# A change to a kernel

A Trainium2 kernel in raw Bass. Each change is traced through the code before it is run; then its result is given, and at the end why.

## The inputs

From the reference program:

~~~python
D_MODEL = 1024
BATCH = 1
SEQ = 256
DEPTH = 1
CTX_LEN = 256
GRID_W = 64
D_MIX = D_MODEL
ATTN_WIDTH = D_MIX // 2
SSM_WIDTH = D_MIX - ATTN_WIDTH
HEAD_DIM = 64
N_Q_HEADS = ATTN_WIDTH // HEAD_DIM
N_KV_HEADS = N_Q_HEADS // 4
KV_WIDTH = N_KV_HEADS * HEAD_DIM
Q_BLOCK = 128
ATTN_SCALE = HEAD_DIM ** -0.5
ROPE_THETA = 10000.0
ROPE_HALF = HEAD_DIM // 2
ROPE_FREQS = ROPE_HALF // 2
SSM_GROUP = 16
N_SSM_GROUPS = SSM_WIDTH // SSM_GROUP
SSM_STATE = 64
N_DIRS = 2
NORM_EPS = 1e-6
Q_END = ATTN_WIDTH
K_END = Q_END + KV_WIDTH
V_END = K_END + KV_WIDTH
GA_END = V_END + ATTN_WIDTH
U_END = GA_END + SSM_WIDTH
IN_WIDTH = U_END + SSM_WIDTH
kernel_name = 'hymba_gqa_s5_diffusion_layer'
~~~

The reference program's inputs, by name, type and shape:

~~~text
x: float32 [1, 256, 1024]
c: float32 [1, 1024]
ctx: float32 [1, 256, 1024]
c_ctx: float32 [1024]
w_ada: float32 [1, 1024, 3072]
b_ada: float32 [1, 3072]
pre_norm: float32 [1, 1024]
post_norm: float32 [1, 1024]
w_in: float32 [1, 1024, 2304]
q_norm: float32 [1, 64]
k_norm: float32 [1, 64]
ssm_lam_re: float32 [1, 2, 32, 64]
ssm_lam_im: float32 [1, 2, 32, 64]
ssm_log_dt: float32 [1, 2, 32]
ssm_b_re: float32 [1, 2, 32, 64, 16]
ssm_b_im: float32 [1, 2, 32, 64, 16]
ssm_c_re: float32 [1, 2, 32, 16, 64]
ssm_c_im: float32 [1, 2, 32, 16, 64]
ssm_d: float32 [1, 32, 16]
w_glu: float32 [1, 512, 512]
b_glu: float32 [1, 512]
w_out: float32 [1, 1024, 1024]
~~~

## The kernel

This version passes the check below. Parts that the changes do not touch are left out, as marked.

~~~python
from contextlib import ExitStack
import concourse.bass as bass
from concourse import mybir
ALU = mybir.AluOpType
ACT = mybir.ActivationFunctionType
F32 = mybir.dt.float32
AX_X = mybir.AxisListType.X
P = 128
D = 1024
KT = D // P
S_LAT = 256
S_CTX = 256
TOK = S_CTX + S_LAT
HD = 64
NH = 8
NKV = 2
KEYT = TOK // P
EPS = 1e-6
G = 32
SP_ = 16
L = 8
NC = S_LAT // L
TAPS = L + 1
SEG = 4
NJ = NC // SEG
ROW = 2 * SEG * 2 * G
GW = G * SP_
SSM_N = 64
Q0, KV0, GA0, U0, GS0 = 0, 512, 768, 1280, 1792
BW = 256
BLK = KT * BW
SLOTS = 5
STREAM = ([("ada", b) for b in (0, 4, 1, 5, 2, 6, 3, 7)]
          + [("u", 0), ("u", 1), ("kv", 0), ("q", 0), ("q", 1), ("ga", 0), ("ga", 1), ("gs", 0), ("gs", 1)]
          + [("ada", 8), ("ada", 9), ("ada", 10), ("ada", 11)]
          + [("T", 0), ("T", 1), ("glu", 0), ("x", 0)]
          + [("out", b) for b in range(4)])
PLACE = {key: n for n, key in enumerate(STREAM)}
def last_reader(n):
    kind, b = STREAM[n]
    if kind == "ada":
        return ("ada", n) if n < 8 else ("gate", b - 8)
    return {"u": ("u", 4 * b + 3), "kv": ("kv", 3), "q": ("q", b), "ga": ("ga", 2 * b + 1),
            "gs": ("gs", 2 * b + 1), "T": ("y", 1), "glu": ("glu", 3)}[kind]
USES = {}
RESULTS = {}
def _results():
    USES.clear()
    RESULTS.clear()
    def put(key, bank):
        USES[bank] = USES.get(bank, 0) + 1
        RESULTS[key] = (bank, USES[bank])
    for b in range(8):
        put(("ada", b), b % 2)
        put(("mT", b), (4, 7)[b % 2])
    for k in range(KT):
        put(("xT", k), 2 + k % 2)
    for n in range(8):
        put(("u", n), n % 2)
        put(("phi", n, 0), 5)
        put(("phi", n, 1), 6)
    for n in range(8):
        put(("UT", n), 2 + n % 2)
    for n in range(8):
        put(("S", n), (4, 7)[n % 2])
    for n in range(4):
        put(("kv", n), n % 2)
    for n in range(2):
        put(("q", n), 5 + n)
    put(("M", 0), 4)
    put(("M", 1), 7)
    put(("M0", 0), 2)
    for n in range(4):
        put(("ga", n), n % 2)
    put(("kT", 0), 3)
    put(("qT", 0), 2)
    put(("qT", 1), 7)
    for n in range(2 * NH):
        put(("sc", n), 4 + n % 3)
        put(("pt", n), 2 + n % 2)
    for n in range(NH // 2):
        put(("o", n), 7)
    for kind, count in (("gs", 4), ("gate", 4), ("gb", 2), ("y", 2), ("yT", 2)):
        for n in range(count):
            put((kind, n), n % 2)
    for n in range(4):
        put(("glu", n), (0, 1, 6, 7)[n])
    for n in range(4):
        put(("out", n), (4, 5, 2, 3)[n])
_results()
BESIDE = [[("gs", 0)], [("gs", 1)], [("gs", 2)], [("gs", 3)], [("gate", n) for n in range(4)],
          [("gb", 0), ("gb", 1)], [("y", 0)], [("y", 1)], [], []]
TWO_PI = 6.283185307179586
PI32 = 3.1415925
INV_2PI = 1.0 / TWO_PI
ROUND = 12582912.0
C1 = 6.28125
C2 = 0.0019350051879882812
C3 = TWO_PI - C1 - C2
MISC = 2
FIRST = {"cc": 2 * KT, "bias": 2 * KT, "pre": KT, "lam": 3 * G}
TABLES = {"quad": P, "id16": SP_, "d": 8, "bglu": 4, "rope": 4 * HD}
def bcast(ap, at, n):
    dims = [list(d) for d in ap.ap]
    dims.insert(at, [0, n])
    return bass.AP(ap.tensor, ap.offset, dims)
def columns(ap, widths):
    views, at = {}, 0
    for name, width in widths.items():
        views[name] = ap[:, at:at + width]
        at += width
    return views
def hymba_layer(nc, x, first_in, ctx_in, w_ada, b_ada_g, post, w_in, qk_norm, bc_in, w_glu, w_out,
                ident_in, tables_in, out):
    kernel_scratch = nc.dram_tensor("toeplitz_rows", [G, SP_, (2 * L - 1) * SP_], F32, kind="Internal")
    rows = kernel_scratch.ap()
    with ExitStack() as stack:
        def sb(name, *shape):
            return stack.enter_context(nc.sbuf_tensor(name, [P, *shape], F32))
        def sem(name):
            return stack.enter_context(nc.semaphore(name))
        ps = stack.enter_context(nc.psum_tensor("ps", [P, 8, 512], F32))
# ... lines 123 to 127 left out
        U = sb("U", G, 2 * NC)
        early = sb("early", 4096)
        qT_mem = sb("qT_mem", NH * S_LAT)
        kT = sb("kT", TOK)
        V = sb("V", KEYT, NKV * HD)
# ... lines 133 to 141 left out
        silu_c = sb("silu_c", KT, 32)
        ssq = sb("ssq", 40)
        rstd = sb("rstd", 40)
        mhalf = sb("mhalf", 32)
        red = sb("red", 8, 2, 2)
        mshift = sb("mshift", KT, 2)
        mgain = sb("mgain", KT, 2)
        nmax = sb("nmax", 2 * NH)
        rsum = sb("rsum", 2 * NH)
        rinv = sb("rinv", 2 * NH)
        first = sb("first", sum(FIRST.values()))
        ccb, bias_ada, pre, lam = columns(first, FIRST).values()
        ccb = ccb.rearrange("p (v k) -> p v k", v=2)
        lam = lam.rearrange("p (i g) -> p i g", i=3)
        tables = sb("tables", sum(TABLES.values()))
        quad, id16, dcol, bglu, ropes = columns(tables, TABLES).values()
        ropes = ropes.rearrange("p (t r d) -> p t r d", t=2, r=2)
        hT = hT_mem[:, :].rearrange("p (k t) -> p k t", k=KT)
        phi = phi_mem[:, :].rearrange("p (g r n) -> p g r n", g=G, r=2)
        S = scan_mem[:, :].rearrange("p (j b s r g) -> p j b s r g", j=NJ, b=2, s=SEG, r=2)
        phiT = scan_mem[:, 0:2048].rearrange("p (b g r t q) -> p b g r t q", b=2, g=4, r=2, t=L)
        vt = scan_mem[:, 2048:4096].rearrange("p (i n) -> p i n", i=4)
        xc = early[:, :].rearrange("p (i d) -> p i d", i=4)
        u_sb = early[:, 0:2048].rearrange("p (g t q) -> p g t q", g=G, t=4)
        neg_c = bc_mem[:, 0:2, :]
        b_blk = early[:, 2048:4096].rearrange("p (r g n) -> p r g n", r=2, g=G)
        raw = early[:, 0:1280].rearrange("p (t n) -> p t n", t=2)
        rot_a = early[:, 1280:1920]
        prob = early[:, 0:2048].rearrange("p (i n) -> p i n", i=4)
        ga = early[:, 2048:3072].rearrange("p (i t) -> p i t", i=4)
        gs = early[:, 3072:4096].rearrange("p (i t) -> p i t", i=4)
        m_ada = V[:, :, :].rearrange("p a b -> p (a b)")[:, 0:512].rearrange("p (b n) -> p b n", b=2)
        w8 = pw
        qT = qT_mem[:, :].rearrange("p (h t) -> p h t", h=NH)
        merged = phi_mem[:, 0:2048].rearrange("p (k t) -> p k t", k=KT)
        hprev = phi_mem[:, 2048:4096].rearrange("p (c r g) -> p c r g", c=NC, r=2)
        PT = phi_mem[:, 4096:8192].rearrange("p (b h k t) -> p b h k t", b=2, h=2, k=KEYT)
        pool_t = pool_mem[:, 0:1024].rearrange("p (i n) -> p i n", i=2)
        m_rows = pool_mem[:, :].rearrange("p (g n) -> p g n", g=8)
        gate_m = bc_mem[:, 0:2, :].rearrange("p a b -> p (a b)")
        post_b = bc_mem[:, 2:4, :].rearrange("p a b -> p (a b)")
        y_sb = hT_mem[:, 0:1024].rearrange("p (t g q) -> p t g q", g=8, t=L)
        yT = hT_mem[:, 1024:2048].rearrange("p (j t c) -> p j t c", j=4, t=L)
        gpost = hT_mem[:, 2048:3072]
        sig = hT_mem[:, 3072:4096].rearrange("p (i t c) -> p i t c", i=4, t=L)
        e_phi = kT[:, :].rearrange("p (t r g) -> p t r g", t=L, r=2)
        prod = bc_mem[:, 0:2, :].rearrange("p c (a g) -> p (c a) g", g=G)
        qsum = kT[:, :].rearrange("p (a g) -> p a g", g=G)
        brow = scan_mem[:, 2048:3072]
        rot_b = scan_mem[:, 3072:3712]
        o_sb = scan_mem[:, 0:2048].rearrange("p (i d) -> p i d", i=2)
        a4 = sb("a4", 4, G)
        a64 = sb("a64", 4, G)
        carry = small[:, 0:4 * SEG - 4, :].rearrange("p (m r) g -> p m r g", r=2)
        skip = sb("skip", 8, SP_)
        sq_junk = sb("sq_junk", HD)
        sq_out = early[:, 0:512]
        slot_loaded = [sem(f"slot_loaded{s}") for s in range(SLOTS)]
        bank_filled = [sem(f"bank_filled{b}") for b in range(8)]
        bank_drained = [sem(f"bank_drained{b}") for b in range(8)]
        first_loaded = sem("first_loaded")
        ident_loaded = sem("ident_loaded")
        xc_loaded = [sem(f"xc_loaded{i}") for i in range(4)]
        bc_loaded = sem("bc_loaded")
        misc_loaded = sem("misc_loaded")
        post_loaded = sem("post_loaded")
        brow_loaded = sem("brow_loaded")
        silu_zeroed = sem("silu_zeroed")
        silu_ready = sem("silu_ready")
        dt_ready = sem("dt_ready")
        damp_ready = sem("damp_ready")
        mag_ready = sem("mag_ready")
        angle_ready = sem("angle_ready")
        trig_ready = sem("trig_ready")
        ssx_ready = sem("ssx_ready")
        rstdx_ready = sem("rstdx_ready")
        xn_ready = sem("xn_ready")
        h_ready = sem("h_ready")
        phiT_ready = sem("phiT_ready")
        epsi_ready = sem("epsi_ready")
        bh_ready = sem("bh_ready")
        pool_consts = sem("pool_consts")
        psi_ready = sem("psi_ready")
        bblk_ready = sem("bblk_ready")
        skip_ready = sem("skip_ready")
        rows_written = sem("rows_written")
        ssqk_ready = sem("ssqk_ready")
        rstdqk_ready = sem("rstdqk_ready")
        w8_ready = sem("w8_ready")
        scan_step = sem("scan_step")
        carry_step = sem("carry_step")
# ... lines 233 to 239 left out
        sig_ready = sem("sig_ready")
        sso_ready = sem("sso_ready")
        sso_sum = sem("sso_sum")
        rstdo_ready = sem("rstdo_ready")
        o_ready = sem("o_ready")
        out_written = sem("out_written")
        dve_step = sem("dve_step")
        act_step = sem("act_step")
        pool_step = sem("pool_step")
        def filled(eng, key):
            bank, use = RESULTS[key]
            eng.wait_ge(bank_filled[bank], use)
            return bank
        def drained(eng, key):
            bank, use = RESULTS[key]
            eng.wait_ge(bank_drained[bank], use)
        def block_of(key):
            return ring[:, PLACE[key] % SLOTS, :]
        def loaded(eng, key):
            n = PLACE[key]
            eng.wait_ge(slot_loaded[n % SLOTS], LOADS[key])
        LOADS = {}
        per_slot = [0] * SLOTS
        for n, key in enumerate(STREAM):
            per_slot[n % SLOTS] += 16 * (L if key[0] == "T" else 1)
            LOADS[key] = per_slot[n % SLOTS]
        block = stack.enter_context(nc.Block())
        @block.sync
        def _(sp):
            def cols(w, c0):
                return w.rearrange("(k p) n -> p k n", p=P)[:, :, c0:c0 + BW]
            sources = {"ada": (w_ada, 0), "u": (w_in, U0), "kv": (w_in, KV0), "q": (w_in, Q0),
                       "ga": (w_in, GA0), "gs": (w_in, GS0), "out": (w_out, 0)}
            sp.dma_start(first[:, :], first_in).then_inc(first_loaded, 16)
            sp.dma_start(ident[:, :], ident_in).then_inc(ident_loaded, 16)
            for i in range(4):
                src = (ctx_in, x)[i // 2]
                sp.dma_start(xc[:, i, :], src[(i % 2) * P:(i % 2 + 1) * P, :]).then_inc(xc_loaded[i], 16)
            for n, key in enumerate(STREAM):
                kind, b = key
                if n == 2:
                    sp.dma_start(bc_mem[:, :, :], bc_in).then_inc(bc_loaded, 16)
                if n >= SLOTS:
                    filled(sp, last_reader(n - SLOTS))
                dst = ring[:, n % SLOTS, :]
                done = slot_loaded[n % SLOTS]
                if kind in sources:
                    w, c0 = sources[kind]
                    sp.dma_start(dst.rearrange("p (k n) -> p k n", k=KT), cols(w, c0 + b * BW)).then_inc(done, 16)
                elif kind == "glu":
                    sp.dma_start(dst.rearrange("p (k n) -> p k n", k=4),
                                 w_glu.rearrange("(k p) n -> p k n", p=P)).then_inc(done, 16)
                elif kind == "x":
                    sp.dma_start(dst.rearrange("p (k n) -> p k n", k=2),
                                 x.rearrange("(k p) n -> p k n", p=P)).then_inc(done, 16)
                else:
                    if b == 0:
                        sp.wait_ge(rows_written, 16 * 12)
                    for t in range(L):
                        src = rows.rearrange("g q n -> q g n")[:, b * 16:b * 16 + 16, (L - 1 - t) * SP_:(2 * L - 1 - t) * SP_]
                        sp.dma_start(dst.rearrange("p (g n) -> p g n", g=16)[t * SP_:(t + 1) * SP_],
                                     src).then_inc(done, 16)
            for t in range(2):
                sp.wait_ge(o_ready, 2 * (t + 1))
                sp.dma_start(out[t * P:(t + 1) * P, :], o_sb[:, t, :]).then_inc(out_written, 16)
            sp.wait_ge(out_written, 32)
        @block.gpsimd
        def _(pool):
            steps = [0]
            def step(ins):
                steps[0] += 1
                ins.then_inc(pool_step, 1)
                return steps[0]
            pool.memset(silu_c[:, :, :], 0.0).then_inc(silu_zeroed, 1)
            pool.memset(mhalf[:, :], -0.5).then_inc(pool_consts, 1)
            pool.memset(bh[:, :, GW:GW + SP_], 0.0).then_inc(pool_consts, 1)
            pool.memset(pw[:, 0, 0, :], 1.0).then_inc(pool_consts, 1)
            pool.memset(pw[:, 0, 1, :], 0.0).then_inc(pool_consts, 1)
            pool.memset(qT[:, :, :], 0.0).then_inc(qT_zeroed, 1)
            def rsqrt(n0, n1, ready, count):
                s = step(pool.tensor_scalar(rstd[:, n0:n1], ssq[:, n0:n1], 1.0 / count, EPS, ALU.mult, ALU.add))
                pool.wait_ge(pool_step, s)
                pool.tensor_tensor(rstd[:, n0:n1], rstd[:, n0:n1], mhalf[:, 0:n1 - n0], ALU.pow).then_inc(ready, 1)
            pool.wait_ge(pool_consts, 4)
            for half in range(2):
                pool.wait_ge(ssx_ready, 2 * half + 2)
                rsqrt(2 * half, 2 * half + 2, rstdx_ready, D)
            pool.wait_ge(bc_loaded, 16)
            pool.wait_ge(epsi_ready, 2)
            pool.wait_ge(bh_ready, 1)
            s = step(pool.tensor_scalar(neg_c[:, :, :], bc_mem[:, 2:4, :], -1.0, 0.0, ALU.mult, ALU.add))
            pool.wait_ge(pool_step, s)
            def cmat(ap, g0):
                return bcast(ap[:, g0 * SP_:(g0 + 4) * SP_].rearrange("p (g q) -> p g q", g=4), 2, L)
            def power(r, g0):
                return bcast(e_psi[:, :, r, g0:g0 + 4].rearrange("p t g -> p g t"), 3, SP_)
            def spread_b():
                filled(pool, ("xT", KT - 1))
                s = step(pool.memset(b_blk[:, :, :, :], 0.0))
                pool.wait_ge(pool_step, s)
                for r in range(2):
                    for d in range(2):
                        pool.tensor_copy(b_blk[d * 64:(d + 1) * 64, r, :, d * SP_:(d + 1) * SP_],
                                         bh[d * 64:(d + 1) * 64, r, 0:GW].rearrange("p (g q) -> p g q", g=G))\
                            .then_inc(bblk_ready, 1)
                        pool.wait_ge(bblk_ready, 2 * r + d + 1)
            added = [0, 0]
            for g0 in range(0, G, 4):
# ... lines 348 to 357 left out
                for r in range(2):
                    pool.wait_ge(pool_step, made[r])
                    added[r] = step(pool.tensor_tensor(out_[r], out_[r], tmp[r], ALU.add))
            step(pool.tensor_copy(psi[:, 0, :, 0, :], bc_mem[:, 2, :].rearrange("p (g q) -> p g q", g=G)))
            pool.wait_ge(pool_step, steps[0])
# ... lines 363 to 370 left out
            for key in (("M", 0), ("M", 1), ("M0", 0)):
                drained(pool, key)
            for j in range(4):
                for p0, c0, c1, r0 in ((0, 0, SP_, L - 1), (0, SP_, L * SP_, L), (SP_, 2 * SP_, TAPS * SP_, 0)):
                    dst = rows.rearrange("g q n -> q g n")[:, j * 8:j * 8 + 8, r0 * SP_:r0 * SP_ + c1 - c0]
                    pool.dma_start(dst, m_rows[32 * j + p0:32 * j + p0 + SP_, :, c0:c1]).then_inc(rows_written, 16)
            pool.wait_ge(hprev_ready, 8)
            pool.dma_start(brow[0:1, :], b_ada_g).then_inc(brow_loaded, 16)
            for t in range(2):
                pool.wait_ge(sso_sum, t + 1)
                rsqrt(36 + t, 37 + t, rstdo_ready, D)
        @block.scalar
        def _(act):
            def load(dst, src, s):
                act.dma_start(dst, src).then_inc(s, 16)
            load(tables[:, :], tables_in, misc_loaded)
            load(gains[:, :, :], bass.AP(qk_norm.tensor, qk_norm.offset, [[0, P], [HD, 2], [1, HD]]), misc_loaded)
# ... lines 388 to 395 left out
            for i in range(4):
                act.wait_ge(xc_loaded[i], 16)
                if i:
                    act.wait_ge(ssx_ready, i)
                act.activation(phi_mem[:, 0:1024], xc[:, i, :], ACT.Square, accum_out=ssq[:, i:i + 1]).then_inc(ssx_ready, 1)
            def copy_xT(k):
                bank = filled(act, ("xT", k))
                act.activation(hT[:, k, :], ps[:, bank, :], ACT.Copy).then_inc(bank_drained[bank], 1)
            def copy_ada(b):
                bank = filled(act, ("ada", b))
                if b >= 2:
                    filled(act, ("mT", b - 2))
                act.activation(m_ada[:, b % 2, :], ps[:, bank, 0:BW], ACT.Copy).then_inc(bank_drained[bank], 1)
            def copy_phi(n):
                for h in range(2):
                    bank = filled(act, ("phi", n, h))
                    act.activation(phi[:, 4 * n + 2 * h:4 * n + 2 * h + 2, :, :].rearrange("p g r n -> p (g r n)"),
                                   ps[:, bank, :], ACT.Copy).then_inc(bank_drained[bank], 1)
# ... lines 414 to 444 left out
            def act_chain(ins):
                chain[0] += 1
                ins.then_inc(act_step, 1)
                act.wait_ge(act_step, chain[0])
            for n in range(4):
                bank = filled(act, ("kv", n))
                dst = kc_raw[:, n, :] if n < 2 else raw[:, n - 2, 512:640]
                act_chain(act.activation(dst, ps[:, bank, 0:P], ACT.Copy))
                act.activation(V[:, n, :], ps[:, bank, P:2 * P], ACT.Copy).then_inc(bank_drained[bank], 1)
            for t in range(2):
                bank = filled(act, ("q", t))
                act.activation(raw[:, t, 0:512], ps[:, bank, :], ACT.Copy).then_inc(bank_drained[bank], 1)
            for t in range(2):
                drained(act, ("q", t))
                for h in range(10):
                    act_chain(act.activation(sq_junk[:, :], raw[:, t, h * HD:(h + 1) * HD], ACT.Square,
                                             accum_out=ssq[:, 4 + 10 * t + h:5 + 10 * t + h]))
                act.activation(sq_junk[:, :], kc_raw[:, t, 0:HD], ACT.Square,
                               accum_out=ssq[:, 24 + 2 * t:25 + 2 * t]).then_inc(ssqk_ready, 1)
                act.wait_ge(ssqk_ready, 2 * t + 1)
                act.activation(sq_junk[:, :], kc_raw[:, t, HD:2 * HD], ACT.Square,
                               accum_out=ssq[:, 25 + 2 * t:26 + 2 * t]).then_inc(ssqk_ready, 1)
                act.wait_ge(ssqk_ready, 2 * t + 2)
            for h in range(2):
# ... lines 469 to 477 left out
            for t in range(2):
                bank = filled(act, ("qT", t))
                for half in range(2):
                    rows_ = slice(64 * half, 64 * half + 64)
                    ins = act.activation(qT[rows_, 4 * half:4 * half + 4, t * P:(t + 1) * P],
# ... lines 483 to 487 left out
            def copy_pt(n):
                bank = filled(act, ("pt", n))
                h, t = n // 2, n % 2
                if h >= 4:
                    act.wait_ge(bank_filled[7], RESULTS[("o", h // 2 - 2)][1])
                act.activation(PT[:, (h // 2) % 2, h % 2, :, t * P:(t + 1) * P],
                               ps[:, bank, :].rearrange("p (k t) -> p k t", k=KEYT), ACT.Copy).then_inc(bank_drained[bank], 1)
# ... lines 495 to 530 left out
            for n in range(4):
                bank = filled(act, ("out", n))
                if n:
                    act.wait_ge(sso_ready, n)
                act.activation(sq_out[:, :], ps[:, bank, :], ACT.Square, accum_out=ssq[:, 28 + n:29 + n]).then_inc(sso_ready, 1)
        @block.vector
        def _(dve):
            steps = [0]
            def step(ins):
                steps[0] += 1
                ins.then_inc(dve_step, 1)
                return steps[0]
            def settle(s=None):
                dve.wait_ge(dve_step, steps[0] if s is None else s)
# ... lines 545 to 577 left out
            settle()
            ts(sm(9), sm(7), -1.0, TWO_PI / 4, ALU.mult, ALU.add).then_inc(angle_ready, 1)
            step(tt(sm(12), lr, lr, ALU.mult))
            step(tt(sm(13), li, li, ALU.mult))
# ... lines 582 to 604 left out
            for i in range(4):
                dve.wait_ge(rstdx_ready, i // 2 + 1)
                ts(xc[:, i, :], xc[:, i, :], rstd[:, i:i + 1], None, ALU.mult).then_inc(xn_ready, 1)
            dve.wait_ge(pool_consts, 4)
            def double(tab, n):
                m = min(n, tab.shape[1] - 1 - n)
                t4 = [vt[:, i, 0:m * G].rearrange("p (e g) -> p e g", g=G) for i in range(4)]
                cmul(tab[:, n + 1:n + 1 + m, 0, :], tab[:, n + 1:n + 1 + m, 1, :], tab[:, 1:1 + m, 0, :], tab[:, 1:1 + m, 1, :],
                     bcast(tab[:, n, 0, :], 1, m), bcast(tab[:, n, 1, :], 1, m), t4)
                settle()
# ... lines 615 to 621 left out
            def gq(ap):
                return ap.rearrange("p (g q) -> p g q", g=G)
            def phi_batch(n):
# ... lines 625 to 640 left out
                settle(s2)
                tt(o[:, :, 1], t[2], t[3], ALU.add).then_inc(phiT_ready, 1)
                dve.wait_ge(phiT_ready, 2 * n + 2)
            def ada_reduce(n):
                b = STREAM[n][1]
                bank = filled(dve, ("mT", n))
                dve.tensor_reduce(red[:, b, :, :], ps[:, bank, 0:2 * P].rearrange("p (f j v) -> p f v j", f=2, j=4)[:, :, 0:2, :],
                                  AX_X, ALU.add).then_inc(bank_drained[bank], 1)
            def modulate(pair):
                bank, use = RESULTS[("mT", 2 * pair + 1)]
                dve.wait_ge(bank_drained[bank], use)
                f = slice(2 * pair, 2 * pair + 2)
                step(tt(mshift[:, f, :], red[:, pair, :, :], bcast(bias_ada[:, f], 2, 2), ALU.add))
                step(tt(mgain[:, f, :], red[:, 4 + pair, :, :],
                        bcast(bias_ada[:, 8 + 2 * pair:10 + 2 * pair], 2, 2), ALU.add))
                settle()
                step(stt(mgain[:, f, :], mgain[:, f, :], 1.0, bcast(pre[:, f], 2, 2), ALU.add, ALU.mult))
                settle()
                for k in (2 * pair, 2 * pair + 1):
                    drained(dve, ("xT", k))
                    for v, c0 in ((1, 0), (0, S_CTX)):
                        o = hT[:, k, c0:c0 + 256]
                        ts(o, o, mgain[:, k, v:v + 1], mshift[:, k, v:v + 1], ALU.mult, ALU.add).then_inc(h_ready, 1)
            def discretise_b():
                tmp = [vt[:, i, :].rearrange("p (g q) -> p g q", g=G) for i in range(4)]
                dve.wait_ge(bc_loaded, 16)
                cmul(gq(bh[:, 0, 0:GW]), gq(bh[:, 1, 0:GW]), bcast(sm(20), 2, SP_), bcast(sm(21), 2, SP_),
                     gq(bc_mem[:, 0, :]), gq(bc_mem[:, 1, :]), tmp, last=bh_ready)
                dve.wait_ge(bh_ready, 1)
# ... lines 670 to 680 left out
            def as_matrix(m, re, im):
                step(dve.tensor_copy(m[:, 0, :], re))
                step(dve.tensor_copy(m[:, 2, :], im))
                step(ts(m[:, 1, :], im, -1.0, None, ALU.mult))
                settle()
# ... lines 686 to 692 left out
            for n in range(8):
                drained(dve, ("S", n))
            dve.wait_ge(psi_ready, 1)
            nb = 2 * SEG
            def chunk(mat, b, prev, here, out_, signal, done):
                p_, q_ = prod[:, 0:4 * b, :], qsum[:, 0:2 * b, :]
                matv = bcast(mat[:, :, :].rearrange("p (o k) g -> p o (k g)", o=2), 1, b)
                pk = p_.rearrange("p (b k) g -> p k b g", k=2)
                tt(p_.rearrange("p (b o k) g -> p b o (k g)", b=b, o=2), matv,
                   bcast(prev.rearrange("p (b n) -> p b n", b=b), 2, 2), ALU.mult).then_inc(signal, 1)
                dve.wait_ge(signal, done + 1)
                tt(q_, pk[:, 0], pk[:, 1], ALU.add).then_inc(signal, 1)
                dve.wait_ge(signal, done + 2)
                tt(out_, here, q_.rearrange("p b g -> p (b g)"), ALU.add).then_inc(signal, 1)
            chunk(a4, nb, scan_mem[:, 0:ROW], scan_mem[:, ROW:2 * ROW], scan_mem[:, ROW:2 * ROW], scan_step, 0)
            with dve.Fori(1, NJ - 1) as j:
# ... lines 709 to 725 left out
            for r in range(2):
# ... lines 727 to 729 left out
                settle()
                step(tt(t1, t1, t2, ALU.subtract if r == 0 else ALU.add))
                settle()
                for d, j_first, j_rest, order in ((0, 0, slice(1, NJ), slice(None)),
                                                  (1, NJ - 1, slice(NJ - 2, None, -1), slice(None, None, -1))):
                    h = slice(64 * d, 64 * d + 64)
                    dve.tensor_copy(hp[h, j_first, order, r, :], t1[h, 0]).then_inc(hprev_ready, 1)
                    tt(hp[h, j_rest, order, r, :], t1[h, 1:NJ], S[h, 0:NJ - 1, 1, :, r, :], ALU.add).then_inc(hprev_ready, 1)
                dve.wait_ge(hprev_ready, 4 * (r + 1))
            bank = filled(dve, ("M0", 0))
            dve.wait_ge(skip_ready, 1)
            tt(m_rows[:, :, 0:SP_], ps[:, bank, 0:8 * SP_].rearrange("p (g n) -> p g n", g=8), skip[:, :, :], ALU.add)\
                .then_inc(bank_drained[bank], 1)
            dve.wait_ge(misc_loaded, 16 * MISC)
# ... lines 744 to 746 left out
            for t in range(2):
                k3 = kc_raw[:, t, :].rearrange("p (h d) -> p h d", h=NKV)
                step(tt(k3, k3, bcast(rstd[:, 24 + 2 * t:26 + 2 * t], 2, HD), ALU.mult))
                settle()
                tt(k3, k3, bcast(gains[:, 1, :], 1, NKV), ALU.mult).then_inc(rot_ready, 1)
            for t in range(2):
                h3 = raw[:, t, :].rearrange("p (h d) -> p h d", h=10)
                a3 = rot_a.rearrange("p (h d) -> p h d", h=10)
                step(tt(h3, h3, bcast(rstd[:, 4 + 10 * t:14 + 10 * t], 2, HD), ALU.mult))
                settle()
                step(tt(h3[:, 0:8], h3[:, 0:8], bcast(gains[:, 0, :], 1, 8), ALU.mult))
# ... lines 758 to 762 left out
                for s_ in range(2):
                    for half in range(2):
                        sin = ropes[:, t, 1, half * 32 + s_ * 16:half * 32 + s_ * 16 + 16]
                        step(tt(b5[:, s_, half::2], h5[:, 1 - s_, half::2], bcast(sin, 1, 10), ALU.mult))
                settle()
                tt(raw[:, t, 0:512].rearrange("p (i half d) -> p half i d", half=2, d=HD),
                   rot_a[:, 0:512].rearrange("p (half i d) -> p half i d", half=2, d=HD),
                   rot_b[:, 0:512].rearrange("p (half i d) -> p half i d", half=2, d=HD), ALU.add).then_inc(rot_ready, 1)
                tt(raw[:, t, 512:640], rot_a[:, 512:640], rot_b[:, 512:640], ALU.add).then_inc(rot_ready, 1)
                dve.wait_ge(rot_ready, 4 + 2 * t)
            def norm(n):
                bank, use = RESULTS[("sc", n)]
                dve.wait_ge(bank_drained[bank], use)
                step(dve.reciprocal(rinv[:, n:n + 1], rsum[:, n:n + 1]))
                settle()
                ts(prob[:, n % 4, :], prob[:, n % 4, :], rinv[:, n:n + 1], None, ALU.mult).then_inc(prob_ready, 1)
            def merge_attn(i):
                bank = filled(dve, ("o", i))
                if i == 0:
                    for n in range(4):
                        drained(dve, ("ga", n))
                tt(merged[:, i, :], ps[:, bank, 0:S_LAT], ga[:, i, :], ALU.mult).then_inc(bank_drained[bank], 1)
            for s in range(NH + 2):
                if s < NH:
                    for t in range(2):
                        n = 2 * s + t
                        bank = filled(dve, ("sc", n))
                        dve.tensor_reduce(nmax[:, n:n + 1], ps[:, bank, :], AX_X, ALU.max, negate=True).then_inc(max_ready, 1)
                    norm(2 * s)
                    norm(2 * s + 1)
                for kind, h in BESIDE[s]:
                    if kind == "gb":
                        dve.wait_ge(post_loaded, 16)
                        bank = filled(dve, ("gb", h))
                        tt(gpost[:, h * 512:(h + 1) * 512], ps[:, bank, :], post_b[:, h * 512:(h + 1) * 512], ALU.mult)\
                            .then_inc(bank_drained[bank], 1)
                if s >= 3 and s % 2 == 1:
                    merge_attn((s - 3) // 2)
            for h in range(2):
                bank = filled(dve, ("yT", h))
                dve.tensor_copy(yT[:, :, 4 * h:4 * h + 4, :].rearrange("p j t c -> p t j c"),
                                ps[:, bank, :].rearrange("p (t j c) -> p t j c", t=4, j=4)).then_inc(bank_drained[bank], 1)
            dve.wait_ge(gs_ready, 1)
            for h in range(2):
                drained(dve, ("yT", h))
            for n in range(4):
                dve.wait_ge(sig_ready, n + 1)
                step(tt(sig[:, n], sig[:, n], yT[:, n], ALU.mult))
                settle()
                tt(merged[:, 4 + n, :].rearrange("p (c t) -> p t c", t=L), sig[:, n],
                   gs[:, n, :].rearrange("p (c t) -> p t c", t=L), ALU.mult).then_inc(merged_ssm, 1)
            loaded(dve, ("x", 0))
            xr = block_of(("x", 0)).rearrange("p (t n) -> p t n", t=2)
            for h in range(2):
                drained(dve, ("gb", h))
            for t in range(2):
                dve.wait_ge(sso_ready, 2 * t + 2)
                tt(ssq[:, 36 + t:37 + t], ssq[:, 28 + 2 * t:29 + 2 * t], ssq[:, 29 + 2 * t:30 + 2 * t], ALU.add).then_inc(sso_sum, 1)
                dve.wait_ge(rstdo_ready, t + 1)
                for h in range(2):
                    bank, _ = RESULTS[("out", 2 * t + h)]
                    c = slice(512 * h, 512 * h + 512)
                    step(stt(o_sb[:, t, c], ps[:, bank, :], rstd[:, 36 + t:37 + t], gpost[:, c], ALU.mult, ALU.mult))
                    settle()
                    tt(o_sb[:, t, c], o_sb[:, t, c], xr[:, t, c], ALU.add).then_inc(o_ready, 1)
        @block.tensor
        def _(pe):
            mm = pe.matmul
            def free(key):
                bank, use = RESULTS[key]
                if use > 1:
                    pe.wait_ge(bank_drained[bank], use - 1)
                return bank
            def fill(ins, bank):
                ins.then_inc(bank_filled[bank], 1)
            def ada(n, key, b):
                bank = free(key)
                loaded(pe, ("ada", b))
                w = block_of(("ada", b)).rearrange("p (k n) -> p k n", k=KT)
                for k in range(KT):
                    j = k % 4
                    last = mm(ps[32 * j:32 * j + 32, bank, 0:BW], silu_c[:, k, :], w[:, k, :], start=k < 4, stop=k >= 4)
                fill(last, bank)
            def turn_ada(n):
                bank = free(("mT", n))
                drained(pe, ("ada", n))
                for f in range(2):
                    last = pe.transpose(ps[:, bank, f * P:(f + 1) * P], m_ada[:, n % 2, f * P:(f + 1) * P], ident[:, :])
                fill(last, bank)
            def turn_x(k):
                bank = free(("xT", k))
                for i in range(4):
                    if k == 0:
                        pe.wait_ge(xn_ready, i + 1)
                    last = pe.transpose(ps[:, bank, i * P:(i + 1) * P], xc[:, i, k * P:(k + 1) * P], ident[:, :])
                fill(last, bank)
            pe.wait_ge(ident_loaded, 16)
            pe.wait_ge(silu_ready, 1)
            def turn_phi(n):
                pe.wait_ge(phiT_ready, 2 * n + 2)
                for h in range(2):
                    bank = free(("phi", n, h))
                    for i in range(4):
                        g, r = 2 * h + i // 2, i % 2
                        last = pe.transpose(ps[:, bank, i * P:(i + 1) * P],
                                            phiT[:, n % 2, g, r].rearrange("p t q -> p (t q)"), ident[:, :])
                    fill(last, bank)
# ... lines 870 to 879 left out
            def project_u(n):
                b, t = n // 4, n % 4
                bank = free(("u", n))
                loaded(pe, ("u", b))
                w = block_of(("u", b)).rearrange("p (k n) -> p k n", k=KT)
                for k in range(KT):
                    if n == 0:
                        pe.wait_ge(h_ready, 4 * (k // 2) + 2 * (k % 2) + 2)
                    last = mm(ps[:, bank, 0:BW], hT[:, k, t::4], w[:, k, :], start=k == 0, stop=k == KT - 1)
                fill(last, bank)
# ... lines 890 to 893 left out
            for n in range(8):
                drained(pe, ("u", n))
            for n in range(8):
                bank = free(("UT", n))
# ... lines 898 to 901 left out
            for n in range(8):
                drained(pe, ("phi", n, 0))
                drained(pe, ("phi", n, 1))
            for n in range(8):
                bank = free(("S", n))
                r, g0 = n // 4, (n % 4) * 8
                for i in range(8):
                    g = g0 + i
                    drained(pe, ("UT", g // 4))
                    ug = U[:, g, :].rearrange("p (b j) -> p b j", b=2)
                    for d in range(2):
                        last = mm(ps[64 * d:64 * d + 64, bank, i * 64:(i + 1) * 64].rearrange("p (b j) -> p b j", b=2),
                                  phi[:, g, r, 64 * d:64 * d + 64], ug if d == 0 else ug[:, :, ::-1], start=True, stop=True)
                fill(last, bank)
            def project(key, wkey, cols, c0, off=0, done=True):
                bank, use = RESULTS[key]
                if off == 0:
                    free(key)
                loaded(pe, wkey)
                w = block_of(wkey).rearrange("p (k n) -> p k n", k=KT)
                for k in range(KT):
                    last = mm(ps[:, bank, off:off + BW], hT[:, k, c0:c0 + P], w[:, k, :], start=k == 0, stop=k == KT - 1)
                if done:
                    fill(last, bank)
            def project_T(key, wkey, c0):
                bank = free(key)
                loaded(pe, wkey)
                w = block_of(wkey).rearrange("p (k n) -> p k n", k=KT)
                for k in range(KT):
                    last = mm(ps[:, bank, 0:S_LAT], w[:, k, c0:c0 + P], hT[:, k, S_CTX:TOK], start=k == 0, stop=k == KT - 1)
                fill(last, bank)
            for n in range(4):
                project(("kv", n), ("kv", 0), None, n * P)
            for b in range(2):
                for t in range(2):
                    project(("q", t), ("q", b), None, S_CTX + t * P, off=b * BW, done=b == 1)
            pe.wait_ge(bblk_ready, 4)
            pe.wait_ge(psi_ready, 1)
# ... lines 940 to 971 left out
            def scores(n):
                h, t = n // 2, n % 2
                bank = free(("sc", n))
                if n == 0:
                    drained(pe, ("kT", 0))
                    drained(pe, ("qT", 0))
                    drained(pe, ("qT", 1))
                fill(mm(ps[:, bank, :], qT[:, h, t * P:(t + 1) * P], kT[:, :], start=True, stop=True), bank)
            def turn_probs(n):
                bank = free(("pt", n))
                pe.wait_ge(prob_ready, n + 1)
                for k in range(KEYT):
                    last = pe.transpose(ps[:, bank, k * P:(k + 1) * P], prob[:, n % 4, k * P:(k + 1) * P], ident[:, :])
                fill(last, bank)
            def attend(i):
                bank = free(("o", i))
                for n in range(4 * i, 4 * i + 4):
                    drained(pe, ("pt", n))
                kv = i // 2
                for k in range(KEYT):
                    for e in range(2):
                        last = mm(ps[64 * e:64 * e + 64, bank, 0:S_LAT], V[:, k, kv * HD:(kv + 1) * HD], PT[:, i % 2, e, k, :],
                                  start=k == 0, stop=k == KEYT - 1)
                fill(last, bank)
            def gate_rows(h):
                bank = free(("gb", h))
                if h == 0:
                    for n in range(4):
                        drained(pe, ("gate", n))
                    pe.wait_ge(misc_loaded, 16 * MISC)
                    pe.wait_ge(brow_loaded, 16)
                c = slice(512 * h, 512 * h + 512)
                mm(ps[:, bank, :], quad[:, :], gate_m[:, c], start=True, stop=False)
                fill(mm(ps[:, bank, :], quad[0:1, :], brow[0:1, c], start=False, stop=True), bank)
            def ssm_out(h):
                bank = free(("y", h))
                if h == 0:
                    pe.wait_ge(hprev_ready, 8)
                    loaded(pe, ("T", 0))
                    loaded(pe, ("T", 1))
                for i in range(4):
                    for part in range(3):
                        for j in range(4):
# ... lines 1015 to 1017 left out
                            else:
                                T = block_of(("T", g // 16)).rearrange("p (g n) -> p g n", g=16)
                                a, b = U[:, g, NC:2 * NC], T[:, g % 16, :]
                            last = mm(ps[32 * j:32 * j + 32, bank, i * P:(i + 1) * P], a, b, start=part == 0, stop=part == 2)
                fill(last, bank)
            for s in range(NH + 2):
                if s < NH:
                    scores(2 * s)
                    scores(2 * s + 1)
                for kind, n in BESIDE[s]:
                    if kind == "gs":
                        project_T(("gs", n), ("gs", n // 2), (n % 2) * P)
                    elif kind == "gate":
                        ada(n, ("gate", n), 8 + n)
                    elif kind == "gb":
                        gate_rows(n)
                    else:
                        ssm_out(n)
                if 1 <= s <= NH:
                    turn_probs(2 * s - 2)
                    turn_probs(2 * s - 1)
                if s >= 3 and s % 2 == 1:
                    attend((s - 3) // 2)
            def project_out(b, t, half):
                loaded(pe, ("out", b))
                key = ("out", 2 * t + b // 2)
                bank = RESULTS[key][0]
                if b % 2 == 0 and half == 0:
                    free(key)
                w = block_of(("out", b)).rearrange("p (k n) -> p k n", k=KT)
                for k in range(4 * half, 4 * half + 4):
                    last = mm(ps[:, bank, (b % 2) * BW:(b % 2 + 1) * BW], merged[:, k, t * P:(t + 1) * P], w[:, k, :],
                              start=k == 0 and b % 2 == 0, stop=k == KT - 1 and b % 2 == 1)
                if b % 2 == 1 and half == 1:
                    fill(last, bank)
            for i in range(4):
                drained(pe, ("o", i))
            for b in range(2):
                project_out(b, 0, 0)
                project_out(b, 1, 0)
            drained(pe, ("y", 0))
            drained(pe, ("y", 1))
            for h in range(2):
                bank = free(("yT", h))
                for i in range(4):
                    last = pe.transpose(ps[:, bank, i * P:(i + 1) * P], y_sb[:, 4 * h + i].rearrange("p g q -> p (g q)"), ident[:, :])
                fill(last, bank)
            project_out(2, 0, 0)
            project_out(2, 1, 0)
            drained(pe, ("yT", 0))
            drained(pe, ("yT", 1))
            loaded(pe, ("glu", 0))
            w = block_of(("glu", 0)).rearrange("p (k n) -> p k n", k=4)
            for n in range(4):
                bank = free(("glu", n))
                for k in range(4):
                    last = mm(ps[:, bank, 0:S_LAT], w[:, k, n * P:(n + 1) * P], yT[:, k].rearrange("p t c -> p (t c)"),
                              start=k == 0, stop=k == 3)
                fill(last, bank)
            project_out(3, 0, 0)
            project_out(3, 1, 0)
# ... lines 1079 to 1082 left out
def kernel(x, c, ctx, c_ctx, w_ada, b_ada, pre_norm, post_norm, w_in, q_norm, k_norm,
# ... lines 1084 to 1092 left out
    def states(a):
        a = np.asarray(a)[0]
        return np.moveaxis(a, 2, 1).reshape(P, -1)
# ... lines 1096 to 1125 left out
    for name, a in arrays.items():
        arrays[name] = np.ascontiguousarray(a)
        args[name] = nc.dram_tensor(name, arrays[name].shape, F32, kind="ExternalInput").ap()
    args["out"] = nc.dram_tensor("out", (S_LAT, D), F32, kind="ExternalOutput").ap()
# ... lines 1130 to 1133 left out
~~~

## The check

Each version is built for the chip and then run in the instruction-level simulator with its race detector on. The run must end, and the outputs must be finite and agree with the reference within bounds. A version can fail by a data race, a semaphore race, a deadlock, NaN or inf, wrong values, a read of memory that it has not written, or a refusal by the build. The simulator fills memory that was never written with NaN and refuses most reads of bytes that still belong to an earlier tile.

## Change 1, to the kernel above

~~~diff
--- before.py
+++ after.py
@@ -33,7 +33,7 @@
 STREAM = ([("ada", b) for b in (0, 4, 1, 5, 2, 6, 3, 7)]
           + [("u", 0), ("u", 1), ("kv", 0), ("q", 0), ("q", 1), ("ga", 0), ("ga", 1), ("gs", 0), ("gs", 1)]
           + [("ada", 8), ("ada", 9), ("ada", 10), ("ada", 11)]
-          + [("T", 0), ("T", 1), ("glu", 0), ("x", 0)]
+          + [("T", 0), ("T", 1), ("glu", 0)]
           + [("out", b) for b in range(4)])
 PLACE = {key: n for n, key in enumerate(STREAM)}
 def last_reader(n):
@@ -89,7 +89,7 @@
         put(("out", n), (4, 5, 2, 3)[n])
 _results()
 BESIDE = [[("gs", 0)], [("gs", 1)], [("gs", 2)], [("gs", 3)], [("gate", n) for n in range(4)],
-          [("gb", 0), ("gb", 1)], [("y", 0)], [("y", 1)], [], []]
+          [("gb", 0)], [("gb", 1)], [("y", 0)], [], [("y", 1)]]
 TWO_PI = 6.283185307179586
 PI32 = 3.1415925
 INV_2PI = 1.0 / TWO_PI
@@ -173,6 +173,7 @@
         m_ada = V[:, :, :].rearrange("p a b -> p (a b)")[:, 0:512].rearrange("p (b n) -> p b n", b=2)
         w8 = pw
         qT = qT_mem[:, :].rearrange("p (h t) -> p h t", h=NH)
+        xr = qT_mem[:, :].rearrange("p (t n) -> p t n", t=2)
         merged = phi_mem[:, 0:2048].rearrange("p (k t) -> p k t", k=KT)
         hprev = phi_mem[:, 2048:4096].rearrange("p (c r g) -> p c r g", c=NC, r=2)
         PT = phi_mem[:, 4096:8192].rearrange("p (b h k t) -> p b h k t", b=2, h=2, k=KEYT)
@@ -205,6 +206,7 @@
         bc_loaded = sem("bc_loaded")
         misc_loaded = sem("misc_loaded")
         post_loaded = sem("post_loaded")
+        x_loaded = sem("x_loaded")
         brow_loaded = sem("brow_loaded")
         silu_zeroed = sem("silu_zeroed")
         silu_ready = sem("silu_ready")
@@ -281,6 +283,9 @@
                     sp.dma_start(bc_mem[:, :, :], bc_in).then_inc(bc_loaded, 16)
                 if n >= SLOTS:
                     filled(sp, last_reader(n - SLOTS))
+                if key == ("out", 2):
+                    filled(sp, ("sc", 2 * NH - 1))
+                    sp.dma_start(xr[:, :, :], x.rearrange("(t p) n -> p t n", p=P)).then_inc(x_loaded, 16)
                 dst = ring[:, n % SLOTS, :]
                 done = slot_loaded[n % SLOTS]
                 if kind in sources:
@@ -289,9 +294,6 @@
                 elif kind == "glu":
                     sp.dma_start(dst.rearrange("p (k n) -> p k n", k=4),
                                  w_glu.rearrange("(k p) n -> p k n", p=P)).then_inc(done, 16)
-                elif kind == "x":
-                    sp.dma_start(dst.rearrange("p (k n) -> p k n", k=2),
-                                 x.rearrange("(k p) n -> p k n", p=P)).then_inc(done, 16)
                 else:
                     if b == 0:
                         sp.wait_ge(rows_written, 16 * 12)
@@ -300,9 +302,11 @@
                         sp.dma_start(dst.rearrange("p (g n) -> p g n", g=16)[t * SP_:(t + 1) * SP_],
                                      src).then_inc(done, 16)
             for t in range(2):
-                sp.wait_ge(o_ready, 2 * (t + 1))
-                sp.dma_start(out[t * P:(t + 1) * P, :], o_sb[:, t, :]).then_inc(out_written, 16)
-            sp.wait_ge(out_written, 32)
+                for h in range(2):
+                    sp.wait_ge(o_ready, 2 * t + h + 1)
+                    c = slice(512 * h, 512 * h + 512)
+                    sp.dma_start(out[t * P:(t + 1) * P, c], o_sb[:, t, c]).then_inc(out_written, 16)
+            sp.wait_ge(out_written, 64)
         @block.gpsimd
         def _(pool):
             steps = [0]
@@ -811,20 +815,24 @@
                 settle()
                 tt(merged[:, 4 + n, :].rearrange("p (c t) -> p t c", t=L), sig[:, n],
                    gs[:, n, :].rearrange("p (c t) -> p t c", t=L), ALU.mult).then_inc(merged_ssm, 1)
-            loaded(dve, ("x", 0))
-            xr = block_of(("x", 0)).rearrange("p (t n) -> p t n", t=2)
             for h in range(2):
                 drained(dve, ("gb", h))
+            dve.wait_ge(x_loaded, 16)
             for t in range(2):
-                dve.wait_ge(sso_ready, 2 * t + 2)
-                tt(ssq[:, 36 + t:37 + t], ssq[:, 28 + 2 * t:29 + 2 * t], ssq[:, 29 + 2 * t:30 + 2 * t], ALU.add).then_inc(sso_sum, 1)
+                scaled = []
+                for h in range(2):
+                    dve.wait_ge(sso_ready, 2 * t + h + 1)
+                    if h == 1:
+                        tt(ssq[:, 36 + t:37 + t], ssq[:, 28 + 2 * t:29 + 2 * t], ssq[:, 29 + 2 * t:30 + 2 * t], ALU.add)\
+                            .then_inc(sso_sum, 1)
+                    bank, _ = RESULTS[("out", 2 * t + h)]
+                    c = slice(512 * h, 512 * h + 512)
+                    scaled.append(step(tt(o_sb[:, t, c], ps[:, bank, :], gpost[:, c], ALU.mult)))
                 dve.wait_ge(rstdo_ready, t + 1)
                 for h in range(2):
-                    bank, _ = RESULTS[("out", 2 * t + h)]
                     c = slice(512 * h, 512 * h + 512)
-                    step(stt(o_sb[:, t, c], ps[:, bank, :], rstd[:, 36 + t:37 + t], gpost[:, c], ALU.mult, ALU.mult))
-                    settle()
-                    tt(o_sb[:, t, c], o_sb[:, t, c], xr[:, t, c], ALU.add).then_inc(o_ready, 1)
+                    settle(scaled[h])
+                    stt(o_sb[:, t, c], o_sb[:, t, c], rstd[:, 36 + t:37 + t], xr[:, t, c], ALU.mult, ALU.add).then_inc(o_ready, 1)
         @block.tensor
         def _(pe):
             mm = pe.matmul
@@ -1046,12 +1054,12 @@
                     free(key)
                 w = block_of(("out", b)).rearrange("p (k n) -> p k n", k=KT)
                 for k in range(4 * half, 4 * half + 4):
+                    if b == 0 and t == 0 and half == 0:
+                        drained(pe, ("o", k))
                     last = mm(ps[:, bank, (b % 2) * BW:(b % 2 + 1) * BW], merged[:, k, t * P:(t + 1) * P], w[:, k, :],
                               start=k == 0 and b % 2 == 0, stop=k == KT - 1 and b % 2 == 1)
                 if b % 2 == 1 and half == 1:
                     fill(last, bank)
-            for i in range(4):
-                drained(pe, ("o", i))
             for b in range(2):
                 project_out(b, 0, 0)
                 project_out(b, 1, 0)
~~~

### Trace

1. The hunks, in order.
 - `STREAM` loses `("x", 0)`, so the four out blocks move from places 25..28 to 24..27.
 - `BESIDE`: gb0 stays at s=5, gb1 goes to s=6, y0 to s=7, y1 to s=9.
 - `xr` becomes a view of `qT_mem`, split as 2 x 1024.
 - Semaphore `x_loaded` is new.
 - The sync queue loads x into `xr` ahead of out block 2, after a wait on `("sc", 15)`.
 - The old x branch in the stream loop goes.
 - The store is cut into four DMAs of 512 columns, and the end wait becomes 64.
 - The vector tail multiplies by `gpost` per half before the norm is known, then scales by `rstd` and adds `xr`.
 - `project_out` waits for each `("o", k)` ahead of its first four matmuls, in place of one loop.

2. Ring arithmetic. Places: ada 0..7, u 8 and 9, kv 10, q 11 and 12, ga 13 and 14, gs 15 and 16, ada 8..11 at 17..20, T 21 and 22, glu 23, out 24..27. Slots of the out blocks are 4, 0, 1, 2. Their predecessors are 19 (`("gate", 2)`), 20 (`("gate", 3)`), 21 and 22 (both T, `("y", 1)`). All those kinds are in `last_reader`. `PLACE` and `LOADS` are rebuilt from `STREAM`, T counting 16*8 in slots 1 and 2. Nothing follows place 27, so no out block is overwritten.

3. Is y1 still the last reader of both T blocks? The PE issues y0 at s=7 and y1 at s=9, and the Trainium skill's TensorE page says matmuls start and complete in program order. The fill of y1 therefore covers both.

4. PSUM order after the `BESIDE` shift. Bank 0 receives gs0, gs2, gate0, gate2, gb0, y0, yT0, and bank 1 the odd ones. Moving gb1 and the two y keeps that order, so the use numbers in `RESULTS` still count in issue order. `gate_rows(0)` waits for all gate copies, `brow_loaded` and `misc_loaded`; gb1 comes later on the same queue. `ssm_out(0)` keeps the waits for hprev and T ahead of `ssm_out(1)`.

5. Does every consumer visit s=9? PE and vector both run `for s in range(NH + 2)`, ten trips, and `BESIDE` has ten entries. The vector engine serves only gb, at s=5 and s=6, matching the PE. The drain of `("y", h)` is not in the vector code; the scalar loop that would hold it lies in left-out lines 495 to 530. Whether it reaches s=9 cannot be read there; it is left undecided.

6. A cycle through y1? PE at s=9: `ssm_out(1)`, then `attend(3)`. `free(("y", 1))` needs gb1 drained, which the vector engine does at s=6. T0 (place 21) needs gs3 filled and `rows_written` 16*12, both earlier. Out blocks 0 and 1 need only gates 2 and 3. Out block 2 needs y1, which the PE issues before the first `project_out`. No printed wait points forward.

7. x into `qT_mem`: size is NH*S_LAT = 2048 fp32 per partition, exactly 2 x 1024. The source `x.rearrange("(t p) n -> p t n", p=P)` is 128 x 2 x 1024. The readers of `qT` are the 16 `scores` matmuls. The last, n=15, goes to bank 4 and fills it. `filled(sp, ("sc", 2 * NH - 1))` waits for that use; matmuls complete in order, so earlier scores have read too.

8. The earlier writers of those bytes are the Pool memset and the ACT copies. `scores(0)` waits `drained(pe, ("qT", 0))` and `("qT", 1)`, so those copies precede the score that releases the DMA. Bank 4's later fill is `("out", 0)`, a larger count by the same in-order engine, so the wait value has one meaning. No other view of `qT_mem` is printed.

9. Readers of `xr`: `dve.wait_ge(x_loaded, 16)` stands before the loop, and `x_loaded` has one DMA. The Trainium skill's DMA page says only the full 16 means the data landed, so both stt rounds read x complete. The removed `loaded(dve, ("x", 0))` is replaced by this.

10. Vector tail, t=0. h=0 waits `sso_ready` 1: the Square of out 0 (bank 4) is complete, which itself waited for the fill. The tt then reads bank 4 while ACT may read bank 5 for out 1. Could they meet in a bank? For t=0 h=1 the wait is 2, and ACT has moved to bank 2. For t=1 the waits are 3 and 4, banks 2 and 3. ACT is always in a later bank; the PSUM page's collision rule is met.

11. May the PE still write bank 4 then? The fill comes with b=1, half=1, the stop matmul of that bank; no later user of bank 4 is printed. The tt has one PSUM input and one SBUF input, and fp32 output in SBUF, which is legal.

12. The sum: h=1 waits 2t+2, so `ssq[28+2t]` and `ssq[29+2t]` are both written before the add into `ssq[36+t]`. `sso_sum` t+1 releases Pool, which produces `rstdo_ready` t+1. Pool needs nothing later from the vector engine, so no cycle arises.

13. The Trainium skill's VectorE page warns that a same-engine read after write needs a semaphore. Does the stt read stale `o_sb`? `settle(scaled[h])` waits for that half's own step number; h=0 may proceed while h=1 runs, on other columns. `dve_step` is raised in order by one engine, so the earlier value cannot be met by the later step. The `rstd` read is behind `rstdo_ready`.

14. Values: (psum * gpost) * rstd + x equals the old (psum * rstd * gpost) + x except for rounding. All stt operands are in SBUF from partition 0. `gpost` was written behind the two `drained(dve, ("gb", h))` waits.

15. Is `o_sb` free that early? It is `scan_mem[:, 0:2048]`. The printed users, S and phiT, finish before hprev, which y needs; `brow` starts at 2048 and does not overlap.

16. Stores: waits 2t+h+1 run 1, 2, 3, 4; each slice was written by the stt carrying that increment. Four DMAs of 16 make 64, equal to the end wait. The t=1 products go to other bytes than the t=0 stores read.

17. `project_out(0, 0, 0)`: k runs 0..3, waiting o0, o1, o2, o3, each before its `merged[:, k]` is read. Later calls inherit all four by queue order. Glu 3 on bank 7 still has its own `free`.

18. Weighing: no printed access lacks an order. The riskiest new access is the x load over `qT_mem`, closed by `filled(sp, ("sc", 2 * NH - 1))`. The remaining doubt is the unseen scalar loop at s=9, which would show as a hang. The forecast is a pass.

Verdict before the run: it passes the check (chance of passing: 85 in 100).

### Result

The version passed the check.

## Why change 1 passed

A near version failed with a data race:

~~~text
PsumBankConflict: PSUM bank conflict (core 0): Activation READ(ps) and the earlier DVE READ(ps) both use PSUM bank 4, partitions 0-31, and nothing orders them: the earlier instruction is DVE instruction #312 and engine Activation is only synchronized with DVE instructions through #311.
Prior Instruction I-1244 : DVE TensorTensor wait:S[bank_filled4]>=16 out=[dt.float32@scan_mem_set:[[4096, 128], [1, 512]]] in=[dt.float32@ps_set+2048:[[4096, 128], [1, 512]], dt.float32@hT_mem_set+2048:[[4096, 128], [1, 512]]] op=AluOpType.mult  update:S[dve_step]++1
[cut]
~~~

From that version to this one:

~~~diff
--- before.py
+++ after.py
@@ -822,9 +822,11 @@
                 scaled = []
                 for h in range(2):
-                    bank = filled(dve, ("out", 2 * t + h))
+                    dve.wait_ge(sso_ready, 2 * t + h + 1)
+                    if h == 1:
+                        tt(ssq[:, 36 + t:37 + t], ssq[:, 28 + 2 * t:29 + 2 * t], ssq[:, 29 + 2 * t:30 + 2 * t], ALU.add)\
+                            .then_inc(sso_sum, 1)
+                    bank, _ = RESULTS[("out", 2 * t + h)]
                     c = slice(512 * h, 512 * h + 512)
                     scaled.append(step(tt(o_sb[:, t, c], ps[:, bank, :], gpost[:, c], ALU.mult)))
-                dve.wait_ge(sso_ready, 2 * t + 2)
-                tt(ssq[:, 36 + t:37 + t], ssq[:, 28 + 2 * t:29 + 2 * t], ssq[:, 29 + 2 * t:30 + 2 * t], ALU.add).then_inc(sso_sum, 1)
                 dve.wait_ge(rstdo_ready, t + 1)
                 for h in range(2):
~~~

The easiest place to break is PSUM bank 4, where `("out", 0)` has two readers: the scalar engine's `ACT.Square` and the vector engine's new multiply by `gpost`. The PSUM page gives the rule: no two of TensorE, ScalarE and VectorE may access one bank × quadrant at once, reads against reads included.

The change moves the multiply ahead of the norm, but puts `dve.wait_ge(sso_ready, 2 * t + h + 1)` before it. Each Square increments `sso_ready` once, so the multiply of half h starts only after that half's Square has ended. Squares run on banks 4, 5, 2, 3 in turn, so any Square still to come uses another bank.

The near version had `bank = filled(dve, ("out", 2 * t + h))` there. That orders the multiply only after the matmuls. The message shows it: DVE #312, `wait:S[bank_filled4]>=16`, reads `ps_set+2048`, which is bank 4, and nothing orders an Activation read of that bank. The Activation instruction is not printed; it is likely the Square of `("out", 0)`. The kernel before the change was protected by `dve.wait_ge(sso_ready, 2 * t + 2)` ahead of both halves.

On a chip (not run), the PSUM page's measurements would have the near version's overlap raise `PSUM_COLLISION`.

The trace in hindsight. The forecast was right. Step 10 decided it: it named the two readers of the bank and the `sso_ready` counts 1 to 4 that keep them apart.

Step 10 overstates "ACT is always in a later bank": after `sso_ready` 4 no Square remains, so the last multiply has no ACT counterpart. Step 14 says "`gpost` was written behind the two" waits; the writes come earlier and carry the increments those waits count, and the waits stand before the reads.

Step 5 left open whether the left-out scalar lines drain `("y", 1)` at s=9; the run ended with right values, which settles in the simulator that they drain it, not at which point. Step 18 named the `xr` load as the riskiest access; the near version broke at the bank instead.

To carry over. When a PSUM read is moved earlier, check that it still waits for the other engine's read of that bank, not only for the matmul that filled it.
